# Transformer layer: stick-breaking attention, two convolution branches, gated merge, FFN

A Trainium2 kernel in Tile, and a series of changes to it. Each change is traced through the code, then its result is given.

The kernel runs one layer on 512 rows of width 1024, holding most activations feature-major and splitting the data operands of its matmuls into a rounded F32R high part and a low part, so that `mm3` sums three products in PSUM. Weights stream through `raw`, are split into `wh` and `wl` by `wsplit`, and are consumed by generators (`unit`, `values`, `rows_product`) that `tick` advances one step at a time; units also run between the scores, weights and mix stages of the attention heads. TensorE is scheduled manually, in the order in which the code writes its instructions, while ScalarE, VectorE, GpSimd and the DMA queues work around it. Tile derives the semaphores from reads and writes of tiles, and each tag has a fixed number of slots in `BUFS`, with the eight PSUM banks divided among `mm`, `z` and `o`.

## The reference

~~~python
import jax, jax.numpy as jnp
from jax import lax
import numpy as np
D_MODEL = 1024
BATCH = 1
SEQ = 512
DEPTH = 1
N_HEADS = 8
HEAD_DIM = 64
W_ATTN = N_HEADS * HEAD_DIM
C_CONF = D_MODEL // 2
CONF_WIDTH = 31
C_SC = D_MODEL // 2
SC_WIDTH = 3
N_BRANCH = 3
D_FF = ((8 * D_MODEL + 2) // 3 + 255) // 256 * 256
BLOCK_Q = 128
EPS = 1e-6
SPLIT_SIZES = (W_ATTN, W_ATTN, W_ATTN, C_CONF, C_CONF, C_SC, C_SC, C_SC, N_BRANCH * D_MODEL)
SPLIT_IDX = tuple(int(i) for i in np.cumsum(SPLIT_SIZES)[:-1])
N_IN = int(sum(SPLIT_SIZES))
kernel_name = "hybrid_stickbreak_conformer_shortconv_gated"
def rms_norm(x, g):
    xf = x.astype(jnp.float32)
    y = xf * lax.rsqrt(jnp.mean(xf * xf, axis=-1, keepdims=True) + EPS)
    return (y * g.astype(jnp.float32)).astype(x.dtype)
def layer_norm(x, g, b):
    xf = x.astype(jnp.float32)
    mu = jnp.mean(xf, axis=-1, keepdims=True)
    var = jnp.mean(jnp.square(xf - mu), axis=-1, keepdims=True)
    y = (xf - mu) * lax.rsqrt(var + EPS)
    return (y * g.astype(jnp.float32) + b.astype(jnp.float32)).astype(x.dtype)
def causal_depthwise_conv(x, w):
    width, ch = w.shape
    return lax.conv_general_dilated(
        x, w[:, None, :].astype(x.dtype), window_strides=(1,), padding=[(width - 1, 0)],
        dimension_numbers=("NWC", "WIO", "NWC"), feature_group_count=ch)
def stick_breaking_attention(q, k, v):
    b, h, s, dh = q.shape
    nb = s // BLOCK_Q
    scale = float(1.0 / np.sqrt(dh))
    qb = q.reshape(b, h, nb, BLOCK_Q, dh).transpose(2, 0, 1, 3, 4)
    kpos = jnp.arange(s)
    def one_block(args):
        qi, bi = args
        z = jnp.einsum("bhqd,bhkd->bhqk", qi, k, preferred_element_type=jnp.float32) * scale
        qpos = bi * BLOCK_Q + jnp.arange(BLOCK_Q)
        causal = kpos[None, :] < qpos[:, None]
        log_1m_beta = jnp.where(causal, -jax.nn.softplus(z), 0.0)
        rest = lax.cumsum(log_1m_beta, axis=log_1m_beta.ndim - 1, reverse=True) - log_1m_beta
        attn = jnp.where(causal, jnp.exp(jax.nn.log_sigmoid(z) + rest), 0.0)
        return jnp.einsum("bhqk,bhkd->bhqd", attn.astype(v.dtype), v)
    out = lax.map(one_block, (qb, jnp.arange(nb)))
    return out.transpose(1, 2, 0, 3, 4).reshape(b, h, s, dh)
def setup_inputs(seed: int = 0) -> dict:
    key = jax.random.key(seed)
    ks = jax.random.split(key, 20)
    f32 = jnp.float32
    def nrm(k, shape, fan_in):
        return jax.random.normal(k, shape, f32) * (fan_in ** -0.5)
    def gain(k, shape):
        return 1.0 + 0.05 * jax.random.normal(k, shape, f32)
    def small(k, shape):
        return 0.02 * jax.random.normal(k, shape, f32)
    L = DEPTH
    return {
        "x": jax.random.normal(ks[0], (BATCH, SEQ, D_MODEL), f32),
        "mix_norm_g": gain(ks[1], (L, D_MODEL)),
        "w_in": nrm(ks[2], (L, D_MODEL, N_IN), D_MODEL),
        "q_norm_g": gain(ks[3], (L, HEAD_DIM)),
        "k_norm_g": gain(ks[4], (L, HEAD_DIM)),
        "w_attn_out": nrm(ks[5], (L, W_ATTN, D_MODEL), W_ATTN),
        "conf_dw_w": nrm(ks[6], (L, CONF_WIDTH, C_CONF), CONF_WIDTH),
        "conf_dw_b": small(ks[7], (L, C_CONF)),
        "conf_ln_g": gain(ks[8], (L, C_CONF)),
        "conf_ln_b": small(ks[9], (L, C_CONF)),
        "w_conf_out": nrm(ks[10], (L, C_CONF, D_MODEL), C_CONF),
        "sc_conv_w": nrm(ks[11], (L, SC_WIDTH, C_SC), SC_WIDTH),
        "w_sc_out": nrm(ks[12], (L, C_SC, D_MODEL), C_SC),
        "gate_b": small(ks[13], (L, N_BRANCH, D_MODEL)),
        "w_o": nrm(ks[14], (L, D_MODEL, D_MODEL), D_MODEL),
        "ffn_norm_g": gain(ks[15], (L, D_MODEL)),
        "w_ffn_in": nrm(ks[16], (L, D_MODEL, 2 * D_FF), D_MODEL),
        "w_ffn_out": nrm(ks[17], (L, D_FF, D_MODEL), D_FF),
    }
def reference(x, mix_norm_g, w_in, q_norm_g, k_norm_g, w_attn_out, conf_dw_w, conf_dw_b,
              conf_ln_g, conf_ln_b, w_conf_out, sc_conv_w, w_sc_out, gate_b, w_o,
              ffn_norm_g, w_ffn_in, w_ffn_out):
    b, s, _ = x.shape
    for l in range(DEPTH):
        u = rms_norm(x, mix_norm_g[l])
        proj = u @ w_in[l]
        q, k, v, cf_val, cf_gate, sc_x, sc_bg, sc_cg, gates = jnp.split(proj, SPLIT_IDX, axis=-1)
        q = rms_norm(q.reshape(b, s, N_HEADS, HEAD_DIM), q_norm_g[l]).transpose(0, 2, 1, 3)
        k = rms_norm(k.reshape(b, s, N_HEADS, HEAD_DIM), k_norm_g[l]).transpose(0, 2, 1, 3)
        v = v.reshape(b, s, N_HEADS, HEAD_DIM).transpose(0, 2, 1, 3)
        o = stick_breaking_attention(q, k, v).transpose(0, 2, 1, 3).reshape(b, s, W_ATTN)
        y_a = o @ w_attn_out[l]
        hb = cf_val * jax.nn.sigmoid(cf_gate)
        hb = causal_depthwise_conv(hb, conf_dw_w[l]) + conf_dw_b[l]
        hb = jax.nn.silu(layer_norm(hb, conf_ln_g[l], conf_ln_b[l]))
        y_b = hb @ w_conf_out[l]
        hc = sc_bg * causal_depthwise_conv(sc_cg * sc_x, sc_conv_w[l])
        y_c = hc @ w_sc_out[l]
        g = jax.nn.sigmoid(gates.reshape(b, s, N_BRANCH, D_MODEL) + gate_b[l])
        merged = g[:, :, 0] * y_a + g[:, :, 1] * y_b + g[:, :, 2] * y_c
        x = x + merged @ w_o[l]
        hf = rms_norm(x, ffn_norm_g[l]) @ w_ffn_in[l]
        gt, up = jnp.split(hf, 2, axis=-1)
        x = x + (jax.nn.silu(gt) * up) @ w_ffn_out[l]
    return x
_drawn_inputs = setup_inputs
def setup_inputs(seed=0):
    import zlib
    import numpy as np
    out = dict(_drawn_inputs(seed))
    spreads = {}
    factors = {'q_norm_g': 6.522,
     'k_norm_g': 8.0,
     'conf_dw_b': 4.864,
     'conf_ln_g': 3.39,
     'conf_ln_b': 8.0,
     'gate_b': 8.0}
    for name, (base, spread) in spreads.items():
        noise = np.random.default_rng([zlib.crc32(name.encode()), seed]).standard_normal(out[name].shape)
        drawn = base * np.exp(spread * noise) if base else spread * noise
        out[name] = __import__('jax').numpy.asarray(drawn.astype(out[name].dtype))
    for name, factor in factors.items():
        out[name] = (out[name] * factor).astype(out[name].dtype)
    return out
~~~

## The kernel

This version passes the check below.

~~~python
from contextlib import ExitStack
import concourse.bass as bass
import concourse.tile as tile
from concourse import mybir
from concourse._compat import with_exitstack
from concourse.masks import make_identity
F32 = mybir.dt.float32
F32R = mybir.dt.float32r
AF = mybir.ActivationFunctionType
ALU = mybir.AluOpType
PSUM = bass.MemoryType.PSUM
P = 128
S = 512
D = 1024
KT = D // P
NT = S // P
NH = 8
DFF = 2816
EPS = 1e-6
CW = 31
SCW = 3
BIG = 1e30
CONV_AT = (0, 25, 27, 27)
LAG = 8
PRIO = 2000
TICKS = (3, 4)
CT = 4
POOLW = (2, 3)
C_CONF = CT * P
@with_exitstack
def hybrid_layer(ctx, tc, x, mix_norm_g, w_in, q_norm_g, k_norm_g, w_attn_out, conf_dw_w,
                 conf_dw_b, conf_ln_g, conf_ln_b, w_conf_out, sc_conv_w, w_sc_out, gate_b,
                 w_o, ffn_norm_g, w_ffn_in, w_ffn_out, out):
    nc = tc.nc
    x, w_in, w_o = x[0], w_in[0], w_o[0]
    w_attn_out, w_conf_out, w_sc_out = w_attn_out[0], w_conf_out[0], w_sc_out[0]
    w_ffn_in, w_ffn_out, out = w_ffn_in[0], w_ffn_out[0], out[0]
    pool = lambda name, **kw: ctx.enter_context(tc.tile_pool(name=name, **kw))
    cst = pool("cst", bufs=1)
    sb = pool("sb", bufs=1)
    ps = pool("ps", bufs=1, space=PSUM)
    BUFS = {"raw": 3, "wh": 3, "wl": 3, "u": 16, "m": 18, "b": 8, "v": 2, "cf": 5, "c": 4, "t": 6,
            "s": 2, "a": 4, "l0": 2, "l1": 1, "l2": 1, "mm": 4, "z": 3, "o": 1}
    count = [0]
    def alloc(tag, shape=(P, S), dt=F32):
        count[0] += 1
        where = ps if tag in ("mm", "z", "o") else sb
        return where.tile(list(shape), dt, tag=tag, name=f"{tag}_{count[0]}", bufs=BUFS[tag])
    def psum(tag="mm"):
        return alloc(tag)
    def tmp(dt=F32, shape=(P, S)):
        return alloc("t", shape, dt)
    def table(ins):
        tc.stamp_issue_order_token(ins.ins, "table")
    def exp_log():
        table(nc.scalar.preload_act_table_set("natural_log_exp_and_others"))
    def act(o, i, f, **kw):
        table(nc.scalar.activation(o, i, f, **kw))
    def split_to(hi, lo, src, copy=None, sub=None):
        (copy or nc.scalar.copy)(hi, src)
        (sub or nc.vector.tensor_sub)(lo, src, hi.bitcast(F32))
    def split(src, tag):
        hi, lo = alloc(tag, dt=F32R), alloc(tag, dt=F32R)
        split_to(hi, lo, src)
        return hi, lo
    def mm(o, lhsT, rhs, start, stop):
        nc.tensor.matmul(o, lhsT, rhs, start=start, stop=stop, skip_group_check=True)
    def mm3(o, a, b, start, stop):
        mm(o, a[0], b[0], start, False)
        mm(o, a[0], b[1], False, False)
        mm(o, a[1], b[0], False, stop)
    queue, later = [], []
    def defer(steps, fn):
        later.append([steps, fn])
    def tick(n=1):
        while n and (queue or later):
            if queue:
                try:
                    took = next(queue[0])
                except StopIteration:
                    queue.pop(0)
                    continue
            n -= 1
            for item in list(later):
                item[0] -= 1
                if item[0] <= 0 or not queue:
                    later.remove(item)
                    item[1]()
    def drain():
        while queue or later:
            tick()
    def call(fn):
        fn()
        return
        yield
    def raw(src, kt, width):
        with tc.high_priority():
            t = alloc("raw", (P, kt, width))
            nc.sync.dma_start(t, src.rearrange("(k p) n -> p k n", p=P))
        return t
    nsplit = [0]
    def wsplit(src):
        nsplit[0] += 1
        kt, n = src.shape[1], src.shape[2]
        with tc.high_priority():
            hi, lo = alloc("wh", (P, kt, n), F32R), alloc("wl", (P, kt, n), F32R)
            split_to(hi, lo, src, sub=nc.gpsimd.tensor_sub if nsplit[0] in POOLW else None)
        return hi, lo
    def unit(src, j, a, done):
        src, a = src(), a()
        w = wsplit(src[:, :, j * P:(j + 1) * P])
        kt = src.shape[1]
        o = psum()
        for k in range(kt):
            mm3(o, (w[0][:, k, :], w[1][:, k, :]), a[k], k == 0, k == kt - 1)
            if k == kt - 1:
                done(o)
            yield
    def once(fn):
        box = []
        def get():
            if not box:
                box.append(fn())
            return box[0]
        return get
    def in_raw(col, w=None):
        return once(lambda: raw((w_in if w is None else w)[:, col:col + 2 * P], KT, 2 * P))
    ctx.enter_context(tc.manual_schedule(engines={mybir.EngineType.PE}))
    def load_x(tag):
        t = []
        for i in range(NT):
            t.append([alloc(tag) for _ in range(2)])
            for n in range(2):
                nc.sync.dma_start(t[i][n], x[i * P:(i + 1) * P, n * S:(n + 1) * S])
        return t
    def xblock(t, i, f):
        return t[i][f // 4][:, f % 4 * P:(f % 4 + 1) * P]
    with tc.high_priority(offset=1000000):
        xt = load_x("m")
    rows_w = alloc("s", (P, P))
    rows = alloc("s", (P, P))
    rows_g = cst.tile([KT, P], F32, name="rows_g")
    nc.scalar.dma_start(rows_g, mix_norm_g[0].rearrange("(k p) -> k p", p=P))
    at = {}
    r = 0
    for name, src, n in (("dw_b", conf_dw_b[0], CT),
                         ("ln_g", conf_ln_g[0], CT), ("ln_b", conf_ln_b[0], CT),
                         ("sc_w", sc_conv_w[0].rearrange("t c -> (t c)"), SCW * CT),
                         ("gate_b", gate_b[0].rearrange("t c -> (t c)"), 3 * KT),
                         ("ffn_g", ffn_norm_g[0], KT)):
        nc.sync.dma_start(rows[r:r + n, :], src.rearrange("(k p) -> k p", p=P))
        at[name] = r
        r += n
    for name, src in (("q_g", q_norm_g), ("k_g", k_norm_g)):
        for h in range(2):
            nc.sync.dma_start(rows[r:r + 1, h * 64:(h + 1) * 64], src)
        at[name] = r
        r += 1
    nr = r
    nw = CW * CT
    nc.sync.dma_start(rows_w[:nw, :], conf_dw_w[0].rearrange("t (c p) -> (t c) p", p=P))
    ident_f = alloc("c", (P, P))
    make_identity(nc, ident_f)
    identr = cst.tile([P, P], F32R, name="identr")
    nc.gpsimd.tensor_copy(identr, ident_f)
    ident = identr.bitcast(F32)
    big_ident = cst.tile([P, P], F32R, name="big_ident")
    nc.gpsimd.tensor_scalar_mul(big_ident, ident_f, BIG)
    eps = cst.tile([P, 1], F32, name="eps")
    nc.gpsimd.memset(eps, EPS)
    cols = cst.tile([P, nr], F32, name="cols")
    cols_w = cst.tile([P, nw], F32, name="cols_w")
    cols_g = cst.tile([P, KT], F32, name="cols_g")
    def transpose_rows(dst, src, n):
        pt = psum("o")
        nc.tensor.transpose(pt[:, :n], src[:n, :], ident[:n, :n])
        nc.vector.tensor_copy(dst, pt[:, :n])
    def col(name, i=0):
        return cols[:, at[name] + i:at[name] + i + 1]
    def const(name, fill):
        t = cst.tile([P, P], F32R, name=name)
        f = tmp(shape=(P, P))
        fill(f)
        nc.gpsimd.tensor_copy(t, f)
        return t
    def filled(v):
        return lambda f: nc.gpsimd.memset(f, v)
    def below(v):
        def fill(f):
            nc.gpsimd.memset(f, v)
            nc.gpsimd.affine_select(f, f, [[-1, P]], ALU.is_ge, 0.0, base=0, channel_multiplier=1)
        return fill
    def heads(f):
        nc.gpsimd.memset(f, 0.0)
        for h in range(2):
            nc.gpsimd.memset(f[h * 64:(h + 1) * 64, h * 64:(h + 1) * 64], 1.0 / 64)
    def rsqrt(y, m, w):
        t, s = w
        act(t, m, AF.Ln, bias=eps)
        act(y, t, AF.Exp, scale=-0.5)
        nc.scalar.activation(s, y, AF.Square)
        nc.vector.scalar_tensor_tensor(t, m, eps, s, ALU.add, ALU.mult)
        nc.vector.tensor_scalar(t, t, -0.5, 1.5, ALU.mult, ALU.add)
        nc.vector.tensor_mul(y, y, t)
    exp_log()
    transpose_rows(cols_g, rows_g, KT)
    uT = [(alloc("u", dt=F32R), alloc("u", dt=F32R)) for _ in range(KT)]
    pts = [psum(tag) for tag in ["mm"] * 4 + ["z"] * 3 + ["o"]]
    with tc.high_priority(offset=1000000):
        for t in range(NT):
            st = cst.tile([P, 4], F32, name=f"st{t}")
            for n in range(2):
                junk = tmp()
                nc.scalar.activation(junk, xt[t][n], AF.Square, accum_out=st[:, n:n + 1],
                                     scale=1.0 / 32)
            nc.vector.tensor_add(st[:, 0:1], st[:, 0:1], st[:, 1:2])
            rsqrt(st[:, 1:2], st[:, 0:1], (st[:, 2:3], st[:, 3:4]))
            for n in range(2):
                nc.vector.tensor_scalar_mul(xt[t][n], xt[t][n], st[:, 1:2])
            for f in range(KT):
                nc.tensor.transpose(pts[f][:, t * P:(t + 1) * P], xblock(xt, t, f), ident)
        for f in range(KT):
            hi, lo = uT[f]
            g = cols_g[:, f:f + 1]
            nc.scalar.activation(hi, pts[f], AF.Copy, scale=g)
            nc.vector.scalar_tensor_tensor(lo, pts[f], g, hi.bitcast(F32), ALU.mult, ALU.subtract)
    U = lambda: uT
    neg_tri = const("neg_tri", below(-1.0))
    neg_ones = const("neg_ones", filled(-1.0))
    head_mean = const("head_mean", heads)
    cf = []
    marks = []
    def cf_gate(p):
        t = alloc("cf", (P, CW - 1 + S))
        nc.gpsimd.memset(t[:, :CW - 1], 0.0)
        act(t[:, CW - 1:], p, AF.Sigmoid)
        cf.append(t)
    def cf_val(i):
        def done(p):
            marks.append(nc.vector.tensor_mul(cf[i][:, CW - 1:], p, cf[i][:, CW - 1:]))
        return done
    cfg, cfv = [[in_raw(c + i * P) for i in (0, 2)] for c in (2048, 1536)]
    gates = [unit(cfg[i // 2], i % 2, U, cf_gate) for i in range(CT)]
    vals = [unit(cfv[i // 2], i % 2, U, cf_val(i)) for i in range(CT)]
    queue += gates[:2] + vals[:2] + gates[2:]
    tick(1)
    tick(19)
    transpose_rows(cols, rows, nr)
    q_g8 = cst.tile([P, 1], F32, name="q_g8")
    nc.vector.tensor_scalar_mul(q_g8, col("q_g"), 0.125)
    transpose_rows(cols_w, rows_w, nw)
    drain()
    own, other = [(0, 64), (64, 128)], [(64, 128), (0, 64)]
    pairs = [[[], []] for _ in range(NH // 2)]
    def head_norm(g, done):
        def start(p):
            q, sq, sh, sl = tmp(), tmp(), tmp(F32R), tmp(F32R)
            with tc.high_priority(offset=PRIO):
                nc.scalar.activation(sq, p, AF.Square)
                split_to(sh, sl, sq, nc.vector.tensor_copy)
            nc.scalar.activation(q, p, AF.Copy, scale=g)
            def mean():
                m = psum()
                mm(m, head_mean, sh, True, False)
                mm(m, head_mean, sl, False, True)
                y = tmp()
                with tc.high_priority(offset=PRIO):
                    rsqrt(y, m, (sq, tmp()))
                    nc.vector.tensor_mul(y, q, y)
                done(y)
            defer(LAG, mean)
        return start
    def queries(p):
        def done(q):
            for e in range(2):
                a, b = own[e], other[e]
                t1, t2 = alloc("m", dt=F32R), alloc("m", dt=F32R)
                src = q[a[0]:a[1], :]
                hi = t1[a[0]:a[1], :]
                nc.scalar.copy(hi, src)
                nc.scalar.copy(t1[b[0]:b[1], :], src)
                nc.vector.tensor_sub(t2[a[0]:a[1], :], src, hi.bitcast(F32))
                nc.vector.tensor_sub(t2[b[0]:b[1], :], src, hi.bitcast(F32))
                pairs[p][e] += [t1, t2]
        return head_norm(q_g8, done)
    def keys(p):
        def done(kk):
            for e in range(2):
                a, b = own[e], other[e]
                t1 = alloc("m", dt=F32R)
                src = kk[a[0]:a[1], :]
                hi = t1[a[0]:a[1], :]
                nc.scalar.copy(hi, src)
                nc.vector.tensor_sub(t1[b[0]:b[1], :], src, hi.bitcast(F32))
                pairs[p][e].append(t1)
        return head_norm(col("k_g"), done)
    vT = []
    def values():
        o = [psum(tag) for tag in ("z", "z", "z", "o")]
        for kk in range(0, KT, 4):
            t = raw(w_in[kk * P:(kk + 4) * P, 1024:1536], 4, S)
            for k2 in range(0, 4, 2):
                w = wsplit(t[:, k2:k2 + 2, :])
                for k1 in range(2):
                    k = kk + k2 + k1
                    for i in range(NT):
                        a = [u[:, i * P:(i + 1) * P] for u in uT[k]]
                        mm3(o[i], a, (w[0][:, k1, :], w[1][:, k1, :]), k == 0, k == KT - 1)
                        if k == KT - 1:
                            if not vT:
                                vT.extend(alloc("v", (P, 2, NH, 2, 64), F32R) for _ in range(2))
                            hv = vT[i // 2][:, i % 2]
                            split_to(hv[:, :, 0, :], hv[:, :, 1, :],
                                     o[i].rearrange("p (h d) -> p h d", h=NH))
                        yield
    GROUPS = ((3, 2), (1,), (0,))
    def attend(h, oT):
        e, pr = h % 2, h // 2
        q1, q2, k2 = pairs[pr][e]
        L = {}
        po = []
        st = {}
        def spans(g):
            c = 0
            for k in GROUPS[g]:
                yield k, slice(c, c + S - k * P), k * P
                c += S - k * P
        def scores(g):
            z = psum("z")
            n = sum(S - k * P for k in GROUPS[g])
            for i, (k, w, c) in enumerate(spans(g)):
                ks = k2[:, c:c + P]
                mm(z[:, w], ks, q1[:, c:], i == 0, False)
                mm(z[:, w.start:w.start + P], big_ident, neg_tri, False, False)
                mm(z[:, w], ks, q2[:, c:], False, True)
            t = alloc("s")[:, :n]
            z = z[:, :n]
            nc.scalar.activation(t, z, AF.Abs)
            act(t, t, AF.Exp, scale=-1.0)
            act(t, t, AF.Ln, bias=1.0)
            marks.append(nc.vector.scalar_tensor_tensor(t, z, 0.0, t, ALU.max, ALU.add))
            l = alloc(f"l{g}", (P, 2, n), F32R)
            split_to(l[:, 0, :], l[:, 1, :], t, nc.vector.tensor_copy)
            for k, w, c in spans(g):
                L[k] = l[:, :, w]
            st[g] = z, t
        def weights(g):
            z, t = st[g]
            for k, w, c in spans(g):
                for j in range(NT - 1, k, -1):
                    for part in range(2):
                        mm(z[:, w.start + j * P - c:w.stop], neg_ones, L[j][:, part, :], False,
                           False)
                for part in range(2):
                    mm(z[:, w], neg_tri, L[k][:, part, :], False, part == 1)
            act(t, z, AF.Exp)
            n = t.shape[1]
            ah, al = alloc("a", dt=F32R)[:, :n], alloc("a", dt=F32R)[:, :n]
            split_to(ah, al, t)
            st[g] = ah, al
        def mix(g):
            if g == 0:
                po.append(psum("o"))
            ah, al = st[g]
            for k, w, c in spans(g):
                hl = vT[k // 2][:, k % 2, h].rearrange("p i d -> p (i d)")
                mm(po[0][:, c:], hl, ah[:, w], k == NT - 1, False)
                mm(po[0][:, c:], hl, al[:, w], False, k == 0)
            if g == len(GROUPS) - 1:
                a, b = 64 * e, 64 * e + 64
                o = tmp()
                nc.scalar.copy(o[0:64, :], po[0][64:128, :])
                nc.vector.tensor_add(o[a:b, :], po[0][0:64, :], o[0:64, :])
                split_to(oT[0][a:b, :], oT[1][a:b, :], o[a:b, :])
        return scores, weights, mix
    hc = []
    def conv(y, pad, width, w, b):
        if b is None:
            nc.scalar.activation(y, pad[:, :S], AF.Copy, scale=w(0))
        else:
            nc.scalar.activation(y, pad[:, :S], AF.Identity, scale=w(0), bias=b)
        for n in range(1, width):
            nc.vector.scalar_tensor_tensor(y, pad[:, n:n + S], w(n), y, ALU.mult, ALU.add)
        return y
    def short_conv(i):
        cg, ys = {}, {}
        def gate(j):
            def done(p):
                cg[j] = alloc("c")
                nc.scalar.copy(cg[j], p)
            return done
        def value(j):
            def done(p):
                pad = alloc("c", (P, SCW - 1 + S))
                nc.gpsimd.memset(pad[:, :SCW - 1], 0.0)
                nc.vector.tensor_mul(pad[:, SCW - 1:], p, cg[j])
                ys[j] = conv(alloc("c"), pad, SCW, lambda n: col("sc_w", n * CT + i + j), None)
            return done
        def last(j):
            def done(p):
                nc.vector.tensor_mul(ys[j], p, ys[j])
                hc.append(split(ys[j], "m"))
            return done
        for c, f in ((3584, gate), (2560, value), (3072, last)):
            t = in_raw(c + i * P)
            for j in range(2):
                yield unit(t, j, U, f(j))
    exp_log()
    merged = {}
    mT = []
    def branch(g, w, a, last=False):
        for f4 in range(0, KT, 4):
            wy = once(lambda f4=f4: raw(w[:, f4 * P:(f4 + 4) * P], CT, 4 * P))
            for f2 in range(f4, f4 + 4, 2):
                wg = in_raw(4096 + g * D + f2 * P)
                for j in range(2):
                    f = f2 + j
                    s = []
                    def gate(p, f=f, s=s):
                        s.append(tmp())
                        act(s[0], p, AF.Sigmoid, bias=col("gate_b", g * KT + f))
                    def product(y, f=f, s=s):
                        if f not in merged:
                            if f % 4 == 0:
                                merged["tile"] = alloc("v", (P, 4, S))
                            merged[f] = merged["tile"][:, f % 4, :]
                            nc.vector.tensor_mul(merged[f], y, s[0])
                        else:
                            nc.vector.tensor_mul(s[0], y, s[0])
                            nc.vector.tensor_add(merged[f], merged[f], s[0])
                        if last:
                            mT.append(split(merged[f], "m" if f < 4 else "b"))
                    yield unit(wg, j, U, gate)
                    yield unit(wy, f - f4, a, product)
    def query(p):
        return unit(once(lambda: raw(w_in[:, p * P:(p + 1) * P], KT, P)), 0, U, queries(p))
    def key(p):
        return unit(once(lambda: raw(w_in[:, 512 + p * P:512 + (p + 1) * P], KT, P)), 0, U, keys(p))
    queue += [query(0), key(0), values()]
    drain()
    oT = [(alloc("b", dt=F32R), alloc("b", dt=F32R)) for _ in range(NH // 2)]
    sc = list(short_conv(0))
    queue += [query(1), key(1), sc[0], query(2), vals[2], key(2), sc[1], query(3), vals[3], key(3)]
    queue += sc[2:]
    queue += short_conv(2)
    queue += branch(2, w_sc_out, lambda: hc)
    steps = []
    NG = len(GROUPS)
    for i in range(NH * NG + 2):
        if i < NH * NG:
            h, g = divmod(i, NG)
            if g == 0:
                head = attend(h, oT[h // 2])
            steps.append((head, g))
            with tc.high_priority(offset=PRIO):
                head[0](g)
        tick(TICKS[0])
        if 0 < i <= NH * NG:
            hd, g = steps[i - 1]
            with tc.high_priority(offset=PRIO):
                hd[1](g)
        tick(TICKS[1] if i < NH * NG else 8)
        if i > 1:
            hd, g = steps[i - 2]
            with tc.high_priority(offset=PRIO):
                hd[2](g)
    acc = []
    for i in range(CT):
        with tc.issue_after(marks[CONV_AT[i]].ins):
            acc.append(conv(alloc("cf"), cf[i], CW,
                            lambda n: cols_w[:, n * CT + i:n * CT + i + 1], col("dw_b", i)))
    def mean(t, n):
        h, l = tmp(F32R), tmp(F32R)
        nc.scalar.activation(h, t, AF.Copy, scale=-1.0 / n)
        nc.vector.scalar_tensor_tensor(l, t, -1.0 / n, h.bitcast(F32), ALU.mult, ALU.subtract)
        m = psum("z")
        def go():
            mm(m, neg_ones, h, True, False)
            mm(m, neg_ones, l, False, True)
        return m, go
    hb = []
    def conf_mean_start():
        t = tmp()
        nc.vector.tensor_add(t, acc[0], acc[1])
        for i in range(2, CT):
            nc.vector.tensor_add(t, t, acc[i])
        m, go = mean(t, C_CONF)
        def after():
            go()
            conf_var(m)
        defer(8, after)
    def conf_var(m):
        for i in range(CT):
            nc.vector.tensor_sub(acc[i], acc[i], m)
        t = tmp()
        nc.scalar.activation(t, acc[0], AF.Square)
        for i in range(1, CT):
            s = tmp()
            nc.scalar.activation(s, acc[i], AF.Square)
            nc.vector.tensor_add(t, t, s)
        v, go = mean(t, C_CONF)
        def after():
            go()
            conf_swish(v)
        defer(16, after)
    def conf_swish(v):
        exp_log()
        y = tmp()
        rsqrt(y, v, (tmp(), tmp()))
        for i in range(CT):
            nc.vector.tensor_mul(acc[i], acc[i], y)
            s = tmp()
            act(s, acc[i], AF.Sigmoid, scale=col("ln_g", i), bias=col("ln_b", i))
            nc.scalar.activation(acc[i], acc[i], AF.Identity, scale=col("ln_g", i),
                                 bias=col("ln_b", i))
            nc.vector.tensor_mul(acc[i], acc[i], s)
            hb.append(split(acc[i], "m"))
    bra = list(branch(0, w_attn_out, lambda: oT))
    queue += bra[:8] + [call(conf_mean_start)] + bra[8:]
    queue += branch(1, w_conf_out, lambda: hb, last=True)
    drain()
    def rows_product(w, cs, a, banks, done, lag=0):
        n = len(a)
        o = [psum(tag) for tag in banks]
        for k0 in range(0, n, 4):
            kn = min(4, n - k0)
            wt = raw(w[k0 * P:(k0 + kn) * P, cs], kn, S)
            ws = [wsplit(wt[:, i:min(i + 2, kn), :]) for i in range(0, kn, 2)]
            order = [(k, i) for k in range(kn) for i in range(NT)]
            if k0 + kn == n:
                order = [(k, i) for i in range(NT) for k in range(kn)]
            for k, i in order:
                u = [part[:, i * P:(i + 1) * P] for part in a[k0 + k]]
                part = ws[k // 2]
                mm3(o[i], u, (part[0][:, k % 2, :], part[1][:, k % 2, :]), k0 + k == 0,
                    k0 + k == n - 1)
                if k0 + k == n - 1:
                    done(i, o[i])
                yield
    BANKS = (("mm",) * 4, ("z", "z", "z", "o"))
    x1 = []
    for n in range(2):
        t = alloc("v", (P, NT, S))
        nc.sync.dma_start(t, x[:, n * S:(n + 1) * S].rearrange("(t p) f -> p t f", p=P))
        x1.append(t)
    u2 = []
    sumsq = alloc("cf")
    def turn(f):
        pt = psum("mm" if f < KT - 1 else "z")
        for t in range(NT):
            nc.tensor.transpose(pt[:, t * P:(t + 1) * P],
                                x1[f // 4][:, t, f % 4 * P:(f % 4 + 1) * P], ident)
        hi, lo = alloc("u", dt=F32R), alloc("u", dt=F32R)
        g = col("ffn_g", f)
        nc.scalar.activation(hi, pt, AF.Copy, scale=g)
        nc.vector.scalar_tensor_tensor(lo, pt, g, hi.bitcast(F32), ALU.mult, ALU.subtract)
        u2.append((hi, lo))
        s = tmp() if f else sumsq
        nc.scalar.activation(s, pt, AF.Square)
        if f:
            nc.gpsimd.tensor_add(sumsq, sumsq, s)
    for n in range(2):
        def add(i, o, n=n):
            nc.vector.tensor_add(x1[n][:, i, :], o, x1[n][:, i, :])
        queue.append(rows_product(w_o, slice(n * S, (n + 1) * S), mT, BANKS[n], add))
        if n == 1:
            tick(4)
            for f in range(4):
                turn(f)
                tick(4)
        drain()
    rstd = []
    def second_norm():
        m, go = mean(sumsq, D)
        def after():
            go()
            exp_log()
            rstd.append(alloc("cf"))
            rsqrt(rstd[0], m, (alloc("cf"), alloc("cf")))
        defer(8, after)
    half = DFF // P // 2
    later_h = []
    def ffn_in(c, h):
        for j0 in range(0, half, 2):
            n = min(2, half - j0)
            b = (c * half + j0) * P
            wg, wu = [once(lambda o=o, b=b, n=n: raw(w_ffn_in[:, o + b:o + b + n * P], KT, n * P))
                      for o in (0, DFF)]
            for j in range(n):
                pg = []
                def up(pu, pg=pg):
                    def fn():
                        g, u = tmp(), tmp()
                        nc.vector.tensor_mul(g, pg[0], rstd[0])
                        act(g, g, AF.Silu)
                        nc.vector.tensor_mul(u, pu, rstd[0])
                        nc.vector.tensor_mul(g, g, u)
                        h.append(split(g, "m" if len(h) < 9 else "b"))
                    if rstd:
                        fn()
                    else:
                        defer(9, fn)
                yield unit(wg, j, lambda: u2, pg.append)
                yield unit(wu, j, lambda: u2, up)
    for c in range(2):
        h = []
        queue.extend(ffn_in(c, h))
        if c == 0:
            tick(4)
            for f in range(4, KT):
                turn(f)
            tick(1)
            second_norm()
        drain()
        for n in range(2):
            cs = slice(n * S, (n + 1) * S)
            def add(i, o, n=n, cs=cs, c=c):
                if c == 0:
                    nc.vector.tensor_add(x1[n][:, i, :], o, x1[n][:, i, :])
                else:
                    y = tmp()
                    nc.vector.tensor_add(y, o, x1[n][:, i, :])
                    nc.scalar.dma_start(out[i * P:(i + 1) * P, cs], y)
            queue.append(rows_product(w_ffn_out[c * half * P:(c + 1) * half * P], cs, h, BANKS[n],
                                      add))
            drain()
_INS = ["x", "mix_norm_g", "w_in", "q_norm_g", "k_norm_g", "w_attn_out", "conf_dw_w", "conf_dw_b",
        "conf_ln_g", "conf_ln_b", "w_conf_out", "sc_conv_w", "w_sc_out", "gate_b", "w_o",
        "ffn_norm_g", "w_ffn_in", "w_ffn_out"]
_OUTS = [((1, 512, 1024), "float32")]
def kernel(**inputs):
    import numpy as _np
    import concourse.bacc as _bacc
    import concourse.tile as _tile
    from concourse import mybir as _mybir
    from concourse.bass_utils import run_bass_kernel_spmd as _run
    nc = _bacc.Bacc("TRN2", target_bir_lowering=False, num_devices=1)
    arrays, args = {}, []
    for name in _INS:
        a = _np.ascontiguousarray(inputs[name])
        arrays[f"in_{name}_dram"] = a
        args.append(nc.dram_tensor(f"in_{name}_dram", a.shape, _mybir.dt.from_np(a.dtype),
                                   kind="ExternalInput").ap())
    for i, (shape, dtype) in enumerate(_OUTS):
        dt = _mybir.dt.from_np(_np.dtype(dtype))
        args.append(nc.dram_tensor(f"out_{i}_dram", shape, dt, kind="ExternalOutput").ap())
    with _tile.TileContext(nc) as tc:
        hybrid_layer(tc, *args)
    r = _run(nc, [arrays], core_ids=[0])
    got = tuple(r.results[0][f"out_{i}_dram"] for i in range(len(_OUTS)))
    return got[0]
~~~

## The check

Each version is built for the chip and then run in the instruction-level simulator with its race detector on. The run must end, and the outputs must be finite and agree with the reference within bounds. A version can fail by a data race (a PSUM bank conflict among them), a semaphore race, a deadlock, NaN or inf, wrong values, a read of memory that it has not written, or a refusal by the build. The simulator fills memory that was never written with NaN and refuses most reads of bytes that still belong to an earlier tile. Tile gives a tile its slot at its first write; tiles of one tag take their slots in the order in which the code first writes them, while other ready work may be reordered; a deadlock over slots is found when the kernel is built.

## Change 1, to the kernel above

~~~diff
--- before.py
+++ after.py
@@ -20,12 +20,11 @@
 CW = 31
 SCW = 3
 BIG = 1e30
-CONV_AT = (0, 25, 27, 27)
-LAG = 8
-PRIO = 2000
-TICKS = (3, 4)
+CONV_AT = (0, 27, 27, 27)
+LAG = 7
+PRIO = 300
+TICKS = (3, 3)
 CT = 4
-POOLW = (2, 3)
 C_CONF = CT * P
 @with_exitstack
 def hybrid_layer(ctx, tc, x, mix_norm_g, w_in, q_norm_g, k_norm_g, w_attn_out, conf_dw_w,
@@ -56,9 +55,9 @@
         table(nc.scalar.preload_act_table_set("natural_log_exp_and_others"))
     def act(o, i, f, **kw):
         table(nc.scalar.activation(o, i, f, **kw))
-    def split_to(hi, lo, src, copy=None, sub=None):
+    def split_to(hi, lo, src, copy=None):
         (copy or nc.scalar.copy)(hi, src)
-        (sub or nc.vector.tensor_sub)(lo, src, hi.bitcast(F32))
+        nc.vector.tensor_sub(lo, src, hi.bitcast(F32))
     def split(src, tag):
         hi, lo = alloc(tag, dt=F32R), alloc(tag, dt=F32R)
         split_to(hi, lo, src)
@@ -98,13 +97,11 @@
             t = alloc("raw", (P, kt, width))
             nc.sync.dma_start(t, src.rearrange("(k p) n -> p k n", p=P))
         return t
-    nsplit = [0]
     def wsplit(src):
-        nsplit[0] += 1
         kt, n = src.shape[1], src.shape[2]
         with tc.high_priority():
             hi, lo = alloc("wh", (P, kt, n), F32R), alloc("wl", (P, kt, n), F32R)
-            split_to(hi, lo, src, sub=nc.gpsimd.tensor_sub if nsplit[0] in POOLW else None)
+            split_to(hi, lo, src)
         return hi, lo
     def unit(src, j, a, done):
         src, a = src(), a()
@@ -376,9 +373,9 @@
     hc = []
     def conv(y, pad, width, w, b):
         if b is None:
-            nc.scalar.activation(y, pad[:, :S], AF.Copy, scale=w(0))
+            nc.vector.tensor_scalar_mul(y, pad[:, :S], w(0))
         else:
-            nc.scalar.activation(y, pad[:, :S], AF.Identity, scale=w(0), bias=b)
+            nc.vector.tensor_scalar(y, pad[:, :S], w(0), b, ALU.mult, ALU.add)
         for n in range(1, width):
             nc.vector.scalar_tensor_tensor(y, pad[:, n:n + S], w(n), y, ALU.mult, ALU.add)
         return y
@@ -440,8 +437,8 @@
     drain()
     oT = [(alloc("b", dt=F32R), alloc("b", dt=F32R)) for _ in range(NH // 2)]
     sc = list(short_conv(0))
-    queue += [query(1), key(1), sc[0], query(2), vals[2], key(2), sc[1], query(3), vals[3], key(3)]
-    queue += sc[2:]
+    queue += [query(1), key(1), query(2), sc[0], key(2), sc[1], query(3), sc[2], key(3)]
+    queue += sc[3:] + vals[2:]
     queue += short_conv(2)
     queue += branch(2, w_sc_out, lambda: hc)
     steps = []
@@ -509,10 +506,10 @@
         rsqrt(y, v, (tmp(), tmp()))
         for i in range(CT):
             nc.vector.tensor_mul(acc[i], acc[i], y)
+            nc.vector.tensor_scalar(acc[i], acc[i], col("ln_g", i), col("ln_b", i), ALU.mult,
+                                    ALU.add)
             s = tmp()
-            act(s, acc[i], AF.Sigmoid, scale=col("ln_g", i), bias=col("ln_b", i))
-            nc.scalar.activation(acc[i], acc[i], AF.Identity, scale=col("ln_g", i),
-                                 bias=col("ln_b", i))
+            act(s, acc[i], AF.Sigmoid)
             nc.vector.tensor_mul(acc[i], acc[i], s)
             hb.append(split(acc[i], "m"))
     bra = list(branch(0, w_attn_out, lambda: oT))
@@ -546,7 +543,7 @@
     u2 = []
     sumsq = alloc("cf")
     def turn(f):
-        pt = psum("mm" if f < KT - 1 else "z")
+        pt = psum()
         for t in range(NT):
             nc.tensor.transpose(pt[:, t * P:(t + 1) * P],
                                 x1[f // 4][:, t, f % 4 * P:(f % 4 + 1) * P], ident)
~~~

It retunes CONV_AT, LAG, PRIO and TICKS, moves some ScalarE and GpSimd arithmetic to VectorE, queues vals[2:] after sc[3:], and gives every turn(f) an mm tile. Two things are to be checked: whether pairs[pr][e] holds all three tiles before attend(h, oT) unpacks it, and whether marks[27] exists and cf[2] and cf[3] are fully written when their convolutions read them.

`attend(h, oT)` runs at step i = 3h, and each step below 24 ticks 3 + 3 times, so pairs 1, 2 and 3 are unpacked after 36, 72 and 108 ticks. Pair 0 is complete when the `drain()` before the loop returns. A unit over KT = 8 takes eight ticks, so `key(1)`, `key(2)` and `key(3)` end on ticks 16, 40 and 72. Each defers `mean` by LAG = 7, and the deferring tick already counts, so the third tile is appended on ticks 22, 46 and 78. The matching query has appended its two tiles earlier. Every unpacking finds three.

`marks` receives two entries from `vals[:2]`, 24 from `scores` and two from `vals[2:]`, which makes indices 0 to 27. Twelve units precede `vals[2]`, so `vals[2:]` end on ticks 104 and 112 of the loop's 24 × 6 + 2 × 11 = 166. Their multiplications into `cf[2]` and `cf[3]` are traced before the `CONV_AT` loop, whose reads carry a read-after-write dependency on them. `cf_gate` filled both tiles before an earlier `drain()` returned. `turn(7)` finds an `mm` slot too: the open `ffn_in` unit holds one of four, and the readers of `turn(4)` to `turn(6)` do not wait for that unit.

Verdict: it passes the check.

Result: the version passed the check.

## Change 2, on top of change 1

~~~diff
--- before.py
+++ after.py
@@ -20,10 +20,11 @@
 CW = 31
 SCW = 3
 BIG = 1e30
-CONV_AT = (0, 27, 27, 27)
+CONV_AT = (0, 24, 25, 26)
 LAG = 7
 PRIO = 300
-TICKS = (3, 3)
+TICKS = (3, 3, 0)
+LAGS = (2, 1)
 CT = 4
 C_CONF = CT * P
 @with_exitstack
@@ -38,8 +39,8 @@
     cst = pool("cst", bufs=1)
     sb = pool("sb", bufs=1)
     ps = pool("ps", bufs=1, space=PSUM)
-    BUFS = {"raw": 3, "wh": 3, "wl": 3, "u": 16, "m": 18, "b": 8, "v": 2, "cf": 5, "c": 4, "t": 6,
-            "s": 2, "a": 4, "l0": 2, "l1": 1, "l2": 1, "mm": 4, "z": 3, "o": 1}
+    BUFS = {"raw": 3, "wh": 3, "wl": 3, "u": 16, "m": 16, "b": 8, "v": 2, "cf": 5, "c": 4, "t": 5,
+            "s": 3, "a": 4, "l0": 2, "l1": 2, "l2": 1, "mm": 3, "z": 4, "o": 1}
     count = [0]
     def alloc(tag, shape=(P, S), dt=F32):
         count[0] += 1
@@ -202,7 +203,7 @@
     exp_log()
     transpose_rows(cols_g, rows_g, KT)
     uT = [(alloc("u", dt=F32R), alloc("u", dt=F32R)) for _ in range(KT)]
-    pts = [psum(tag) for tag in ["mm"] * 4 + ["z"] * 3 + ["o"]]
+    pts = [psum(tag) for tag in ["mm"] * 3 + ["z"] * 4 + ["o"]]
     with tc.high_priority(offset=1000000):
         for t in range(NT):
             st = cst.tile([P, 4], F32, name=f"st{t}")
@@ -293,7 +294,7 @@
         return head_norm(col("k_g"), done)
     vT = []
     def values():
-        o = [psum(tag) for tag in ("z", "z", "z", "o")]
+        o = [psum("z") for _ in range(NT)]
         for kk in range(0, KT, 4):
             t = raw(w_in[kk * P:(kk + 4) * P, 1024:1536], 4, S)
             for k2 in range(0, 4, 2):
@@ -437,8 +438,8 @@
     drain()
     oT = [(alloc("b", dt=F32R), alloc("b", dt=F32R)) for _ in range(NH // 2)]
     sc = list(short_conv(0))
-    queue += [query(1), key(1), query(2), sc[0], key(2), sc[1], query(3), sc[2], key(3)]
-    queue += sc[3:] + vals[2:]
+    queue += [query(1), key(1), sc[0], query(2), vals[2], key(2), sc[1], query(3), vals[3], key(3)]
+    queue += sc[2:]
     queue += short_conv(2)
     queue += branch(2, w_sc_out, lambda: hc)
     steps = []
@@ -506,10 +507,10 @@
         rsqrt(y, v, (tmp(), tmp()))
         for i in range(CT):
             nc.vector.tensor_mul(acc[i], acc[i], y)
-            nc.vector.tensor_scalar(acc[i], acc[i], col("ln_g", i), col("ln_b", i), ALU.mult,
-                                    ALU.add)
             s = tmp()
-            act(s, acc[i], AF.Sigmoid)
+            act(s, acc[i], AF.Sigmoid, scale=col("ln_g", i), bias=col("ln_b", i))
+            nc.scalar.activation(acc[i], acc[i], AF.Identity, scale=col("ln_g", i),
+                                 bias=col("ln_b", i))
             nc.vector.tensor_mul(acc[i], acc[i], s)
             hb.append(split(acc[i], "m"))
     bra = list(branch(0, w_attn_out, lambda: oT))
@@ -534,7 +535,7 @@
                 if k0 + k == n - 1:
                     done(i, o[i])
                 yield
-    BANKS = (("mm",) * 4, ("z", "z", "z", "o"))
+    BANKS = (("z",) * 4, ("mm", "mm", "mm", "o"))
     x1 = []
     for n in range(2):
         t = alloc("v", (P, NT, S))
@@ -592,7 +593,7 @@
                         act(g, g, AF.Silu)
                         nc.vector.tensor_mul(u, pu, rstd[0])
                         nc.vector.tensor_mul(g, g, u)
-                        h.append(split(g, "m" if len(h) < 9 else "b"))
+                        h.append(split(g, "m" if len(h) < 8 else "b"))
                     if rstd:
                         fn()
                     else:
~~~

It resizes tags in BUFS, redistributes the tiles of pts, values and BANKS between mm, z and o, reorders the queue, and shifts conv anchors, the conf_swish affine and the h split. Two things are to be checked: whether the five t slots cover everything head_norm and its rsqrt hold at once, and whether turn(f) can get an mm slot while rows_product holds BANKS[1].

`head_norm` takes four `t` tiles, `q, sq, sh, sl`. In `mean`, the two `head_mean` matmuls read `sh` and `sl` for the last time before `y` and the scratch tile of `rsqrt` are first written, so those two can reuse the freed slots. With LAG = 7 a query's `mean` fires before the next unit ends. A closing `mix` adds one `o = tmp()`, so the peak is five, and five slots cover it.

`BANKS[1]` is now `("mm", "mm", "mm", "o")` and `mm` has three slots. For n = 1 of `w_o`, `tick(4)` issues k = 0 for i = 0 to 3, so the product's accumulators hold all three `mm` slots. Next the code writes `turn(0)`, whose `pt` is a fourth `mm` tile.

TensorE keeps written order. The transposes of `turn(0)` wait for an `mm` slot. A slot is freed only after `add` reads a finished accumulator, which needs its k = 7 matmuls. Those are written after `turn(0)`, behind the waiting transposes. The circle is closed, with three slots held and none able to be released.

Verdict: it deadlocks.

Result: the version deadlocked.

~~~text
DeadlockException: Deadlock detected!
Tile wh_694_3973 (needed by I-3975, InstTensorCopy from kernel.py::60) is waiting for a slot of tag 'wh' of pool 'sb' (bufs=3); all of that tag's slots are held by wh_672_3865, wh_674_3869, wh_692_3969.
Tile mm_676_3885 (needed by I-3886, InstMatmult from kernel.py::549) is waiting for a slot of tag 'mm' of pool 'ps' (bufs=3); all of that tag's slots are held by mm_667_3859, mm_668_3860, mm_669_3861.
Tile raw_740_4234 (needed by I-4235, InstDMACopy from kernel.py::99) is waiting for a slot of tag 'raw' of pool 'sb' (bufs=3); all of that tag's slots are held by raw_691_3967, raw_696_4029, raw_719_4113.
If the tiles on a line above must be live at the same time, raise bufs= for their tag or give some of them another tag.
  line 645, in kernel: with _tile.TileContext(nc) as tc:
~~~

## Change 3, to the kernel above

~~~diff
--- before.py
+++ after.py
@@ -537,7 +537,7 @@
                 if k0 + k == n - 1:
                     done(i, o[i])
                 yield
-    BANKS = (("mm",) * 4, ("z", "z", "z", "o"))
+    BANKS = (("z",) * 4, ("mm", "mm", "mm", "o"))
     x1 = []
     for n in range(2):
         t = alloc("v", (P, NT, S))
~~~

It changes BANKS so that the first half of each rows_product pair accumulates in four z tiles and the second half in three mm tiles and one o tile. Two things are to be checked: whether turn(f) can get an mm slot while the second w_o product is open, and whether the four accumulators of BANKS[0] can all hold z slots at once.

`mm` has four slots, and the new `BANKS[1]` takes three of them plus `o`. While the second `w_o` product is open, `turn(0)` to `turn(3)` pass one after another through the fourth slot. Each `pt` is read by two ScalarE activations and one VectorE operation, none of which needs the open product. This place would hold.

The new `BANKS[0]` asks for four `z` accumulators, and `"z": 3` gives three slots. The first `w_o` product, n = 0, reaches this before any `turn`. With eight k-tiles its first block uses `order = [(k, i) for k in range(kn) for i in range(NT)]`, so k = 0 is issued for i = 0, 1, 2 and 3 in turn.

The first three matmul groups take all three slots. The group for i = 3 waits for a `z` slot. `o[0]`, `o[1]` and `o[2]` are released only after `done` reads them, which follows their k = 7 matmuls in the second block. TensorE runs in written order, so those matmuls stand behind the waiting one. It waits on releases that only its own successors can bring, a deadlock.

Verdict: it deadlocks.

Result: the version deadlocked.

~~~text
DeadlockException: Deadlock detected!
Tile wh_665_3803 (needed by I-3805, InstTensorCopy from kernel.py::60) is waiting for a slot of tag 'wh' of pool 'sb' (bufs=3); all of that tag's slots are held by wh_658_3741, wh_660_3745, wh_663_3799.
Tile z_656_3738 (needed by I-3758, InstMatmult from kernel.py::67) is waiting for a slot of tag 'z' of pool 'ps' (bufs=3); all of that tag's slots are held by z_653_3735, z_654_3736, z_655_3737.
Tile raw_696_4029 (needed by I-4030, InstDMACopy from kernel.py::99) is waiting for a slot of tag 'raw' of pool 'sb' (bufs=3); all of that tag's slots are held by raw_662_3797, raw_671_3863, raw_691_3967.
If the tiles on a line above must be live at the same time, raise bufs= for their tag or give some of them another tag.
  line 647, in kernel: with _tile.TileContext(nc) as tc:
~~~

## Change 4, to the kernel above

~~~diff
--- before.py
+++ after.py
@@ -546,7 +546,7 @@
     u2 = []
     sumsq = alloc("cf")
     def turn(f):
-        pt = psum("mm" if f < KT - 1 else "z")
+        pt = psum()
         for t in range(NT):
             nc.tensor.transpose(pt[:, t * P:(t + 1) * P],
                                 x1[f // 4][:, t, f % 4 * P:(f % 4 + 1) * P], ident)
@@ -595,7 +595,7 @@
                         act(g, g, AF.Silu)
                         nc.vector.tensor_mul(u, pu, rstd[0])
                         nc.vector.tensor_mul(g, g, u)
-                        h.append(split(g, "m" if len(h) < 9 else "b"))
+                        h.append(split(g, "m" if len(h) < 8 else "b"))
                     if rstd:
                         fn()
                     else:
~~~

It makes turn(f) take an mm tile for every f, the last included, and sends split pairs of h to tag b from the ninth rather than the tenth. Two things are to be checked: whether turn(7) can get an mm slot while the first ffn_in unit keeps its accumulator open, and whether b has free slots for the last three pairs of h.

`turn(4)` to `turn(7)` are written after `tick(4)` has opened the first `ffn_in` unit, which holds one of the four `mm` slots. The `w_o` product of `BANKS[0]`, which also used `mm`, has been drained and its accumulators read by `add`. So `turn(4)`, `turn(5)` and `turn(6)` take the three free slots, and `turn(7)` takes one that an earlier `turn` frees. That release needs two ScalarE activations and one VectorE operation on `pt`, which write `u` and `t` tiles. Neither tag depends on the open unit: `uT` has had its last reader, the eight pairs of `u2` fill exactly 16 `u` slots, and each `t` tile is freed by the GpSimd addition into `sumsq`. `turn(7)` gets its slot.

`half` is 22 // 2 = 11, so `h` has eleven pairs: eight in `m`, 16 of 18 slots, and three in `b`, six of 8. The earlier users of `b`, `oT` and the upper half of `mT`, are last read by matmuls written before `ffn_in`. For c = 1, both `w_ffn_out` products that read the first `h` precede the new units on TensorE. Those reads return the slots.

Verdict: it passes the check.

Result: the version passed the check.

## Change 5, to the kernel above

~~~diff
--- before.py
+++ after.py
@@ -104,7 +104,7 @@
         kt, n = src.shape[1], src.shape[2]
         with tc.high_priority():
             hi, lo = alloc("wh", (P, kt, n), F32R), alloc("wl", (P, kt, n), F32R)
-            split_to(hi, lo, src, sub=nc.gpsimd.tensor_sub if nsplit[0] in POOLW else None)
+            split_to(hi, lo, src)
         return hi, lo
     def unit(src, j, a, done):
         src, a = src(), a()
@@ -205,7 +205,7 @@
     exp_log()
     transpose_rows(cols_g, rows_g, KT)
     uT = [(alloc("u", dt=F32R), alloc("u", dt=F32R)) for _ in range(KT)]
-    pts = [psum(tag) for tag in ["mm"] * 4 + ["z"] * 3 + ["o"]]
+    pts = [psum(tag) for tag in ["mm"] * 3 + ["z"] * 4 + ["o"]]
     with tc.high_priority(offset=1000000):
         for t in range(NT):
             st = cst.tile([P, 4], F32, name=f"st{t}")
~~~

It makes every wsplit compute its low part on VectorE instead of sending two of them to GpSimd, and draws pts from three mm, four z and one o tile. Two things are to be checked: whether wl still receives the source minus the rounded wh for every weight block, and whether all eight pts tiles can hold slots in their tags at once.

`split_to` first runs `nc.scalar.copy` into `hi`, then a subtraction of `hi.bitcast(F32)` from `src` into `lo`. Without the `sub` argument, `(sub or nc.vector.tensor_sub)` selects VectorE for the two blocks that GpSimd handled, with the same operands. The read of `hi` after its write is a dependency that Tile orders across engines. So `wl` still receives the source minus the rounded part for every block.

`pts` now takes `mm` for f = 0 to 2, `z` for f = 3 to 6 and `o` for f = 7. `BUFS` still says `"z": 3`. Each pass t writes one 128-column block into all eight tiles, and the reads that fill `hi` and `lo` come after the t loop and cover all four blocks.

At t = 0 the transposes for f = 3, 4 and 5 occupy the three `z` slots. The one for f = 6 waits. The holders are released after their readers, the readers wait for t = 1 to 3, and those transposes follow f = 6 on TensorE, which keeps written order. Four tiles need three slots at once, and the build deadlocks.

Verdict: it deadlocks.

Result: the version deadlocked.

~~~text
DeadlockException: Deadlock detected!
Tile z_35_137 (needed by I-159, InstMatmult from kernel.py::221) is waiting for a slot of tag 'z' of pool 'ps' (bufs=3); all of that tag's slots are held by z_32_134, z_33_135, z_34_136.
Tile wh_63_364 (needed by I-366, InstTensorCopy from kernel.py::60) is waiting for a slot of tag 'wh' of pool 'sb' (bufs=3); all of that tag's slots are held by wh_49_260, wh_53_292, wh_58_326.
Tile raw_83_500 (needed by I-501, InstDMACopy from kernel.py::99) is waiting for a slot of tag 'raw' of pool 'sb' (bufs=3); all of that tag's slots are held by raw_57_324, raw_66_394, raw_75_461.
If the tiles on a line above must be live at the same time, raise bufs= for their tag or give some of them another tag.
  line 647, in kernel: with _tile.TileContext(nc) as tc:
~~~
